# A change to a kernel

A Trainium2 kernel in raw Bass. Each change is traced through the code before it is run; then its result is given, and at the end why.

## The inputs

From the reference program:

~~~python
D_MODEL = 1024
BATCH = 1
SEQ = 512
DEPTH = 2
DEC_BATCH = 8
DEC_SEQ = 16
PAST_LEN = 256
CHUNK = 64
CONV_W = 4
EPS = 1e-6
SSD_HEADS = 16
SSD_HEAD_DIM = 64
SSD_INNER = SSD_HEADS * SSD_HEAD_DIM
SSD_GROUPS = 2
SSD_STATE = 64
SSD_CONV_DIM = SSD_INNER + 2 * SSD_GROUPS * SSD_STATE
LRU_WIDTH = 1024
LRU_BLOCKS = 16
LRU_BLOCK_DIM = LRU_WIDTH // LRU_BLOCKS
LRU_C = 8.0
PEER_HEADS = 8
PEER_KEYS = 128
PEER_EXPERTS = PEER_KEYS * PEER_KEYS
PEER_KEY_DIM = 256
PEER_TOPK = 16
PEER_BLOCK = 128
Z_END = SSD_INNER
XBC_END = Z_END + SSD_CONV_DIM
DT_END = XBC_END + SSD_HEADS
LX_END = DT_END + LRU_WIDTH
LY_END = LX_END + LRU_WIDTH
GS_END = LY_END + D_MODEL
IN_COLS = GS_END + D_MODEL
kernel_name = 'hybrid_ssd_rglru_peer_stream_step'
~~~

The reference program's inputs, by name, type and shape:

~~~text
x_prompt: float32 [1, 512, 1024]
x_sample: float32 [8, 16, 1024]
c_prompt: float32 [1, 1024]
c_sample: float32 [8, 1024]
state_ssd: float32 [2, 8, 16, 64, 64]
state_ssd_conv: float32 [2, 8, 3, 1280]
state_lru: float32 [2, 8, 1024]
state_lru_conv: float32 [2, 8, 3, 1024]
ln1_w: float32 [2, 1024]
ln2_w: float32 [2, 1024]
w_mod: float32 [2, 1024, 6144]
b_mod: float32 [2, 6144]
w_in: float32 [2, 1024, 6416]
ssd_conv_w: float32 [2, 4, 1280]
ssd_conv_b: float32 [2, 1280]
ssd_dt_bias: float32 [2, 16]
ssd_a_log: float32 [2, 16]
ssd_d: float32 [2, 16]
ssd_norm_w: float32 [2, 1024]
lru_conv_w: float32 [2, 4, 1024]
lru_conv_b: float32 [2, 1024]
lru_wa: float32 [2, 16, 64, 64]
lru_ba: float32 [2, 1024]
lru_wx: float32 [2, 16, 64, 64]
lru_bx: float32 [2, 1024]
lru_lambda: float32 [2, 1024]
w_br_ssd: float32 [2, 1024, 1024]
w_br_lru: float32 [2, 1024, 1024]
w_out: float32 [2, 1024, 1024]
peer_wq: float32 [2, 1024, 2048]
peer_k1: float32 [2, 128, 128]
peer_k2: float32 [2, 128, 128]
peer_u: float32 [2, 16384, 1024]
peer_v: float32 [2, 16384, 1024]
final_norm_w: float32 [1024]
~~~

## The kernel

This version passes the check below. Parts that the changes do not touch are left out, as marked.

~~~python
import concourse.bass as bass
from concourse import mybir
from contextlib import ExitStack
F32 = mybir.dt.float32
U32 = mybir.dt.uint32
ALU = mybir.AluOpType
ACT = mybir.ActivationFunctionType
AX = mybir.AxisListType
DEPTH, D, P = 2, 1024, 128
KT = D // P
H = P // 2
SEQ, STREAMS, SLEN = 512, 8, 16
TT = SEQ + STREAMS * SLEN
NT = TT // P
HEADS, HD, NS = 16, 64, 64
CONVC = D + 4 * NS
W = 4
HIST = W - 1
# ... lines 19 to 26 left out
Z0, X0, DT0, LX0, LY0, GS0, GL0 = 0, D, D + CONVC, D + CONVC + HEADS, 2 * D + CONVC + HEADS, 3 * D + CONVC + HEADS, \
    4 * D + CONVC + HEADS
NEG = -3.0e38
# ... lines 30 to 36 stand in the diff
OPENS = [LAYER.index(l) for l in range(DEPTH)]
ENDS = [OPENS[l] + len(GROUPS[l]) - 1 for l in range(DEPTH)]
STARTS = {LAYER[r] * NT + FIRST[r]: r for r in range(REGIONS)}
KEPT = {s: i for l in range(DEPTH) for i, s in enumerate(s for s in range(l * NT, l * NT + NT) if s not in STARTS)}
# ... lines 41 to 45 left out
N1_SQ = (0, 0, 1, 1, 2, 2, 3, 3)
N2_SQ = (2, 3, 4, 5, 6, 7, 8, 9)
# ... lines 48 to 54 stand in the diff
    b["OUT"] = b["M"] + 33
    b["Q"] = b["OUT"] + 18
    b["END"] = b["Q"] + 22
    return b
BASE = [bases(r) for r in range(REGIONS)]
# ... lines 60 to 66 stand in the diff
    return SHARE[max((BASE[r][name], name) for name in SHARE if BASE[r][name] <= i)[1]]
TAKE_OUT, TURN_OUT, ADD = (2, 3), (3, 5), (4, 6)
TURN_H, COPY_H = ((5, 6), (8, 11)), ((6, 7), (9, 12))
def around(s, p):
# ... lines 71 to 74 left out
    past = BLOCKS * s + block - 1 if i >= BLOCKS * (passes(s) - 1) and BLOCKS * s + block else None
    if s == 0 and i == BLOCKS:
# ... lines 77 to 83 stand in the diff
    fresh = [(0, p) for p in range(PAIRS)]
    for i in range(LENGTH[0]):
# ... lines 86 to 141 left out
    return sum(1 for u in range(s + 1) if same_group(u))
# ... lines 143 to 148 left out
def segment(s, u):
    i, place = divmod(u, length(s))
    h, block = divmod(i, BLOCKS)
# ... lines 152 to 161 stand in the diff
    ctx = ExitStack()
    with ctx:
        def sb(name, shape, dt=F32):
            return ctx.enter_context(nc.sbuf_tensor(name, shape, dt))
        def sem(name):
            return ctx.enter_context(nc.semaphore(name))
# ... lines 168 to 175 stand in the diff
        U = {n: sem("setup_" + n) for n in ("c", "exp", "ax", "vectors")}
        projected = sem("projected")
        S = {n: sem(n) for n in PER}
        E = {n: sem("peer_" + n) for n in ("ready", "spread", "dots", "gelu", "wgt", "diag", "used", "osb", "h_turned", "h_rows",
                                           "o_turned", "o_read", "exp_in", "exp_out")}
        F = {n: sem("final_" + n) for n in ("sq", "sum", "mean", "root", "y", "turned", "copied")}
        stepped = sem("dve_step")
        def at(name, n, i=0):
            return n * PER[name] + i + 1
# ... lines 185 to 206 left out
        blend = sb("blend", [P, P])
# ... lines 208 to 210 left out
        modE = sb("modE", [P, DEPTH, 6 * KT, 9])
# ... lines 212 to 215 left out
        after = [sb(f"after{s}", [P, P]) for s in range(2)]
# ... lines 217 to 221 left out
        tails = sb("tails", [P, 18, 27])
# ... lines 223 to 231 left out
        lruN = sb("lruN", [P, KT, 9])
        first8 = sb("first8", [P, 8])
        RM = 10624
        region = sb("region", [P, RM])
# ... lines 236 to 238 left out
        def room(lo, *shape):
            n = 1
            for s in shape:
                n *= s
            assert lo + n <= RM, (lo, n)
            v = region[:, lo:lo + n]
            if len(shape) == 2:
                return v.rearrange("p (a b) -> p a b", a=shape[0])
            if len(shape) == 3:
                return v.rearrange("p (a b c) -> p a b c", a=shape[0], b=shape[1])
            return v
        def b16(ap, n=SLEN):
            return ap.unsqueeze(len(ap.shape)).to_broadcast([*ap.shape, n])
# ... lines 252 to 258 left out
        def by_stream(v):
            return v.rearrange("p (b t) -> p b t", t=SLEN)
        class Layout:
            def __init__(self, r):
# ... lines 263 to 267 left out
                self.xbc = room(0, 10, N)
                self.gates = room(8 * N, 2, N)
                self.lx = room(10 * N, KT, N)
                self.mixed = room(18 * N, KT, N)
                self.m1 = room(26 * N, N)
                self.sq4 = room(0, 4, N)
                self.rs = room(4 * N, N)
                at = 10 * N
# ... lines 276 to 290 stand in the diff
                z = 18 * N
                self.zth, self.zsq, self.zt, self.zrs = room(z, 2, N), room(z + 2 * N, 2, N), room(z + 4 * N, N), room(z + 5 * N, N)
                self.lpad = room(24 * N, 2, self.pad + 1)
                self.lacc = room(24 * N + 2 * (self.pad + 1), self.pad + 1)
                self.lru = [room(18 * N + i * N, N) for i in range(8)]
                self.rec = room(26 * N, N)
                self.qT = room(10 * N, 2, 2, N)
            def streams(self, v):
                return v[:, HIST + self.PN:self.pad].rearrange("p (b t) -> p b t", b=STREAMS)
# ... lines 300 to 304 left out
        with nc.Block() as block:
            @block.sync
            def _(sp):
                n = 0
                def load(src, size=D):
                    nonlocal n
                    if n >= SLOTS:
                        sp.wait_ge(projected, n - SLOTS + 1)
                    sp.dma_start(wslot[:, n % SLOTS, 0:size], src).then_inc(wready[n % SLOTS], 16)
# ... lines 314 to 316 left out
                def mod_chunk(c):
                    if c >= 4:
                        sp.wait_ge(S["mod_main"], c - 3)
                    sp.dma_start(mod_slab[:, c % 4, :], a["w_modt"].rearrange("l c p k -> p (l c) k")[:, c, :]).then_inc(mod_in[c % 4], 16)
                sp.dma_start(xT[:], a["x_t"].rearrange("p (k t) -> p k t", k=KT)).then_inc(loaded["x"], 16)
                sp.dma_start(cin, a["c_t"].rearrange("p (k s) -> p k s", k=KT)).then_inc(loaded["c"], 16)
                sp.dma_start(vec[:], a["vectors"].rearrange("p (l c) -> p l c", l=DEPTH)).then_inc(loaded["vec"], 16)
                for c in range(4):
                    mod_chunk(c)
                def small_ones(l):
                    if l:
                        sp.wait_ge(S["dt_mm"], OPENS[l])
                        sp.wait_ge(S["xfill"], at("xfill", OPENS[l] - 1, 17))
                        sp.wait_ge(S["scores"], at("scores", OPENS[l] - 1, 7))
                    sp.dma_start(wdt[:], a["w_dt"].rearrange("p (l c) -> p l c", l=DEPTH)[:, l, :]).then_inc(loaded["wdt"], 16)
                    sp.dma_start(histT[:], a["histories"].rearrange("p (l j c) -> p l j c", l=DEPTH, j=18)[:, l, :, :]).then_inc(loaded["hist"], 16)
                    sp.dma_start(kT[:], a["keys"].rearrange("p (l i k) -> p l i k", l=DEPTH, i=2)[:, l, :, :]).then_inc(loaded["keys"], 16)
# ... lines 334 to 347 stand in the diff
                    if r == OPENS[l]:
                        small_ones(l)
# ... lines 350 to 426 left out
            def _(pe):
# ... lines 428 to 519 left out
                def ssd_tile(r, u, i):
# ... lines 521 to 541 left out
                    if i in (2, 3):
                        for q in (2 * i - 4, 2 * i - 3):
                            pe.wait_ge(*((S["ea"], at("ea", tt, q)) if i == 2 else (S["e"], at("e", tt, q - 2))))
                            pe.matmul(bank(5 + q % 2), after[s][:], heads4(q), start=True, stop=True).then_inc(S["seg"], 1)
                    if i in (4, 5):
                        q = i - 4
                        pe.wait_ge(S["w"], at("w", tt, q))
                        if q == 0:
                            pe.wait_ge(S["xdt"], at("xdt", tt))
# ... lines 551 to 557 left out
                        if not s:
                            rows = slice(64 * q, 64 * q + 64)
# ... lines 560 to 565 left out
                    if i == 5 and not s:
                        pe.wait_ge(S["xw"], at("xw", tt))
                        pe.wait_ge(S["btok"], at("btok", tt))
                        pe.wait_ge(S["e"], at("e", tt, 2))
                        for q in range(2):
                            last = pe.matmul(bank(5)[64 * q:64 * q + 64, :], lay.btok[:, q * NS:(q + 1) * NS],
                                             lay.xw[:, 8 * q:8 * q + 8, :].rearrange("p h c -> p (h c)"), start=True, stop=True)
                        last.then_inc(S["stadd"], 1)
# ... lines 574 to 590 stand in the diff
                        pe.wait_ge(S["dtax"], l + 1)
                        for j in range(8):
# ... lines 593 to 609 stand in the diff
                        last.then_inc(S["stout"], 1)
                def ssd_stage(r, i):
                    for u in range(COUNT[r]):
                        ssd_tile(r, u, i - 6 * u)
                def z_stage(r, i):
                    lay = G[r]
                    l = lay.l
                    if 0 <= i < 8:
# ... lines 618 to 621 left out
                        else:
                            pe.wait_ge(S["ys"], at("ys", l * 4 + lay.t + lay.nt - 1, i))
# ... lines 624 to 630 left out
                def lx_stage(r, i):
                    lay = G[r]
                    if 0 <= i < 8:
                        if i < 2:
                            pe.wait_ge(S["zg"], at("zg", r, 6 + i))
                        else:
                            pe.wait_ge(S["xfill"], at("xfill", r, 10 + i - 2))
# ... lines 638 to 841 left out
            def _(act):
                def norm(n, i, squares, mean):
# ... lines 844 to 858 left out
                    if mean + 3 <= i < mean + 7:
                        for k in (2 * (i - mean - 3), 2 * (i - mean - 3) + 1):
# ... lines 861 to 865 left out
                            act.activation(v, v, ACT.Identity, scale=modE[:, l, scale * KT + k, 0:1],
                                           bias=modE[:, l, shift * KT + k, 0:1]).then_inc(S["modulated"], 1)
                def modulation(c):
# ... lines 869 to 871 left out
                    if c == 12:
                        act.wait_ge(S["state"], at("state", 0, COUNT[0]))
                    act.activation(mod_row, bank(5), ACT.Copy).then_inc(S["mod_row"], 1)
                def fill(r, j, xpad):
# ... lines 876 to 879 left out
                    act.wait_ge(projected, POS[r, "X" if j < 10 else "LX"] + (j if j < 10 else j - 10) + 1)
                    if j % 10 >= 2 or j in (10, 11):
                        act.wait_ge(S["conved"], at("conved", r, j - 2))
                    if not lay.first:
                        act.activation(x[:, 0:HIST], carry[:, j, :], ACT.Copy)
# ... lines 885 to 893 stand in the diff
                        if i == 1 and lay.first:
                            act.wait_ge(S["zeroed"], at("zeroed", lay.l, 0))
                        elif i == 1 and lay.sample:
                            act.wait_ge(loaded["hist"], 16 * (lay.l + 1))
                        fill(r, i - 1, lay.xpad)
                    if 2 <= i < 12:
                        j = i - 2
                        act.wait_ge(S["conved"], at("conved", r, j))
                        if j >= 2:
# ... lines 903 to 910 stand in the diff
                        act.wait_ge(S["dt_ax"], r + 1)
                        n = lay.nt * HEADS
                        act.activation(spw[:, 0, 0:n], spw[:, 0, 0:n], ACT.Exp).then_inc(S["dt_ex"], 1)
                def ssd_tile(r, u, i):
# ... lines 915 to 918 left out
                    if i == 1:
                        act.wait_ge(S["front"], tt + 1)
                        if tt:
                            act.wait_ge(S["xw"], tt)
                            act.wait_ge(S["state"], at("state", l, t))
                        act.activation(ex[:], bank(7)[:, 0:48], ACT.Exp).then_inc(S["ex"], 1)
                    if i == 2:
                        for hh in range(2):
# ... lines 927 to 929 left out
                            act.activation(lay.ea[:, 4 * hh:4 * hh + 4, :].rearrange("p h q -> p (h q)"), bank(5 + hh), ACT.Exp)\
                               .then_inc(S["ea"], 1)
# ... lines 932 to 936 left out
                    if s:
                        dst = a["new_ssd_sample"].rearrange("l b (i hh) p n -> (hh p) l i b n", hh=2)
                        if i == 8:
                            act.wait_ge(S["dec"], l + 1)
# ... lines 941 to 947 stand in the diff
                            out = a["new_ssd_prompt"].rearrange("l o (q j hh) p n -> (hh p) (l o) q j n", q=2, hh=2)
# ... lines 949 to 959 stand in the diff
                def z_stage(r, i):
                    lay = G[r]
                    if 1 <= i < 9:
                        j = i - 1
                        act.wait_ge(projected, POS[r, "Z"] + j + 1)
                        if j >= 2:
                            act.wait_ge(S["zg"], at("zg", r, j - 2))
                        act.activation(lay.zth[:, j % 2, :], bank(3 + j % 2)[:, 0:lay.N], ACT.Tanh, scale=0.5).then_inc(S["zth"], 1)
                    if 2 <= i < 10:
# ... lines 969 to 972 left out
                        act.activation(lay.zsq[:, j % 2, :], lay.xbc[:, j, :], ACT.Square).then_inc(S["zsq"], 1)
# ... lines 974 to 976 left out
                def lx_stage(r, i):
                    lay = G[r]
# ... lines 979 to 984 stand in the diff
                def lru_stage(r, i):
# ... lines 986 to 992 left out
                    if 1 <= i < 9:
                        k = i - 1
                        R, I, Gl = (lay.lru[2 * n + k % 2] for n in (0, 1, 3))
                        if k >= 2:
                            act.wait_ge(S["lr_fin"], at("lr_fin", r, k - 2))
# ... lines 998 to 1000 left out
                        act.wait_ge(projected, POS[r, "LRU"] + 2 * k + 2)
                        act.activation(R, bank(5)[:, 0:lay.N], ACT.Tanh, scale=0.5, bias=vec[:, l, BA + k:BA + k + 1]).then_inc(S["gates_read"], 1)
                        act.activation(I, bank(6)[:, 0:lay.N], ACT.Tanh, scale=0.5, bias=vec[:, l, BX + k:BX + k + 1]).then_inc(S["gates_read"], 1)
                        act.wait_ge(S["gates_read"], at("gates_read", r, 2 * k))
                        act.activation(R, R, ACT.Tanh, scale=lamH[:, l, k:k + 1], bias=lamH[:, l, k:k + 1]).then_inc(S["lr_t"], 1)
                        act.activation(Gl, bank(3 + k % 2)[:, 0:lay.N], ACT.Gelu_apprx_tanh).then_inc(S["lr_g"], 1)
                def merge_stage(r, i):
                    lay = G[r]
                    l = lay.l
                    if 1 <= i < 33 and i % 2:
                        j, q = divmod(i - 1, 4)
                        q //= 2
                        act.wait_ge(projected, POS[r, "M"] + 4 * j + 2 * q + 1)
# ... lines 1014 to 1017 left out
                        act.activation(lay.gates[:, q, :], bank(3 + 2 * q)[:, 0:lay.N], ACT.Tanh, scale=0.5).then_inc(S["mg"], 1)
                    if lay.sample and 3 <= i < 17 and i % 2:
# ... lines 1020 to 1028 stand in the diff
                            name, lo, hi = (("conv", 0, 4), ("conv", 4, 8), ("conv", 8, 10), ("lconv", 0, 4), ("lconv", 4, 8))[n]
                            new_p, new_s = a["new_ssd_conv_prompt" if name == "conv" else "new_lru_conv_prompt"], \
                                a["new_ssd_conv_sample" if name == "conv" else "new_lru_conv_sample"]
                            w = (hi - lo) * P
                            act.dma_start(new_p.rearrange("l b w c -> (l b w) c")[l * 3:l * 3 + 3, lo * P:hi * P], rows[0:3, 0:w]).then_inc(written, 16)
                            act.dma_start(new_s.rearrange("l b w c -> (l b w) c")[l * 24:l * 24 + 24, lo * P:hi * P], rows[3:27, 0:w]).then_inc(written, 16)
                        else:
                            c = slice((n - 5) * 512, (n - 4) * 512)
                            act.dma_start(a["new_lru_prompt"].rearrange("l b c -> (l b) c")[l:l + 1, c], rows[0:1, :]).then_inc(written, 16)
                            act.dma_start(a["new_lru_sample"].rearrange("l b c -> (l b) c")[l * 8:l * 8 + 8, c], rows[1:9, :]).then_inc(written, 16)
                def q_stage(r, i):
                    lay = G[r]
                    l, s = lay.l, lay.l * NT + lay.t
                    if i == 1 and r == 0:
                        act.wait_ge(S["qturn"], 1)
                        for half in range(2):
                            act.activation(hrow[:, 0, half * 512:(half + 1) * 512], bank(5 + half), ACT.Copy).then_inc(E["h_rows"], 1)
                    if 1 <= i < 17:
                        n = i - 1
                        j, q = divmod(n, 2)
                        act.wait_ge(projected, POS[r, "Q"] + n + 1)
                        if j >= 2:
                            act.wait_ge(S["scores"], at("scores", r, j - 2))
                        act.activation(lay.qT[:, j % 2, q, :], bank(3 + q)[:, 0:lay.N], ACT.Copy).then_inc(S["q_taken"], 1)
# ... lines 1053 to 1061 left out
                def final(t, i):
# ... lines 1063 to 1076 left out
                    if i == 7:
                        act.wait_ge(F["copied"], 2 * t + 2)
                        dst = a["y_prompt"].rearrange("o (t p) d -> p (o t) d", p=P)[:, t, :] if t < 4 else a["y_sample"].rearrange("b t d -> (b t) d")
# ... lines 1080 to 1149 left out
                act.activation(negA[:], vec[:, :, ALOG:ALOG + HEADS], ACT.Exp).then_inc(U["exp"], 1)
# ... lines 1151 to 1158 left out
                for e, steps in PLAN:
                    for r, i in steps[:1]:
                        mix(r, i)
                    if e:
                        pair(*e)
# ... lines 1164 to 1171 stand in the diff
                def st(ins):
                    nonlocal steps_done
                    ins.then_inc(stepped, 1)
                    steps_done += 1
# ... lines 1176 to 1199 left out
                def norm(n, i, mean):
# ... lines 1201 to 1213 left out
                    if i == mean + 6 and lay.sample:
# ... lines 1215 to 1219 left out
                        dve.tensor_tensor(v, v, b16(modE[:, l, shift * KT:(shift + 1) * KT, 1:9]), ALU.add).then_inc(S["sampled"], 1)
                def modulation(c):
# ... lines 1222 to 1227 left out
                    if i in (3, 9):
                        v = modE[:, l, 4 * i - 4:4 * i + 4, :]
                        ln = LN1 if i == 3 else LN2
                        dve.scalar_tensor_tensor(v, v, 1.0, b16(vec[:, l, ln:ln + KT], 9), ALU.add, ALU.mult).then_inc(S["modset"], 1)
# ... lines 1232 to 1235 left out
                def convolve(r, j, xpad, acc):
# ... lines 1237 to 1240 left out
                    jj = j if j < 10 else j - 10
                    dve.wait_ge(S["xfill"], at("xfill", r, j))
                    if 2 <= j < 10:
                        dve.wait_ge(S["xth"], at("xth", r, j - 2))
# ... lines 1245 to 1247 left out
                    if j == 10 and lay.sample:
                        dve.wait_ge(S["sadd"], at("sadd", l, 7))
# ... lines 1250 to 1256 stand in the diff
                    w = lambda k: vec[:, l, wcol + k * n + jj:wcol + k * n + jj + 1]
                    st(dve.tensor_scalar(y, x[:, 0:NY], w(0), vec[:, l, bcol + jj:bcol + jj + 1], ALU.mult, ALU.add))
# ... lines 1259 to 1261 left out
                        settle()
                    if j < 10:
# ... lines 1264 to 1271 stand in the diff
                def x_stage(r, i):
                    lay = G[r]
                    l = lay.l
                    n = lay.nt * HEADS
                    v = dt[:, 0:lay.nt, :].rearrange("p t h -> p (t h)")
                    if i == 0 and lay.first:
                        dve.memset(lay.xpad[:, :, 0:HIST], 0.0).then_inc(S["zeroed"], 1)
                    if i == 1:
                        dve.wait_ge(S["dt_mm"], r + 1)
                        dve.tensor_tensor(dt[:, 0:lay.nt, :], bank(7)[:, 0:n].rearrange("p (t h) -> p t h", h=HEADS),
                                          vec[:, l, DTB:DTB + HEADS].unsqueeze(1).to_broadcast([P, lay.nt, HEADS]), ALU.add)\
# ... lines 1283 to 1287 left out
                    if 2 <= i < 12:
                        j = i - 2
# ... lines 1290 to 1297 stand in the diff
                    if i == 3:
                        dve.wait_ge(S["dt_ex"], r + 1)
                        softplus_out(v, n, v)
                        dve.tensor_tensor(dta[:, 0:lay.nt, :], dt[:, 0:lay.nt, :],
                                          negA[:, l:l + 1, :].to_broadcast([P, lay.nt, HEADS]), ALU.mult).then_inc(S["dt"], 1)
                def ssd_tile(r, u, i):
# ... lines 1304 to 1308 left out
                    ys = lay.xbc[:, 0:KT, tok]
                    if i == 0:
                        if t == 0:
                            dve.memset(stT[:], 0.0).then_inc(S["state"], 1)
                        if u == 0:
                            dve.wait_ge(S["dt"], r + 1)
                            dve.wait_ge(S["silued"], at("silued", r, 9))
                            if l and lay.first:
                                dve.wait_ge(written, 256)
# ... lines 1318 to 1321 left out
                    if i == 1:
                        dve.wait_ge(S["front"], tt + 1)
                        dve.tensor_tensor(lay.xdt, bank(3, 2).rearrange("p (h c) -> p h c", h=HEADS), b16(dt[:, u, :], HD), ALU.mult)\
                           .then_inc(S["xdt"], 1)
                        dve.wait_ge(S["ex"], tt + 1)
                        dve.tensor_copy(lay.btok, bank(7)[:, 384:512]).then_inc(S["btok"], 1)
                        dve.tensor_tensor(lay.cbm, bank(7)[:, 64:320].rearrange("p (g q) -> p g q", g=2),
                                          upto[s][:].unsqueeze(1).to_broadcast([P, 2, P]), ALU.mult).then_inc(S["cbm"], 1)
                    if i == 2:
                        dve.wait_ge(S["xdt"], tt + 1)
                        dve.tensor_tensor(lay.xw, lay.xdt, b16(ex[:, 16:32], HD), ALU.mult).then_inc(S["xw"], 1)
                        dve.wait_ge(S["ea"], at("ea", tt, 1))
                        dve.tensor_tensor(lay.ea, lay.ea, lay.xbc[:, 9:10, tok].to_broadcast([P, KT, P]), ALU.mult).then_inc(S["cw"], 1)
                        st(dve.tensor_tensor(ys, ys, b16(vec[:, l, DD:DD + KT], P), ALU.mult))
                    if i in (3, 4):
                        q = i - 3
                        dve.wait_ge(S["e"], at("e", tt, 2 * q + 1))
                        dve.wait_ge(S["cbm"], tt + 1)
                        v = lay.e[:, 8 * q:8 * q + 8, :]
                        dve.tensor_tensor(v, v, lay.cbm[:, q, :].unsqueeze(1).to_broadcast([P, 8, P]), ALU.mult).then_inc(S["w"], 1)
                    if i in (5, 6) and not s:
# ... lines 1343 to 1346 left out
                        dve.tensor_tensor(v, bank(3 + q).rearrange("p (k q) -> p k q", k=4), v, ALU.add).then_inc(S["ys"], 1)
                    if i == 6 and not s:
                        dve.wait_ge(S["state"], at("state", l, t))
                        for q in range(2):
                            rows = slice(64 * q, 64 * q + 64)
# ... lines 1352 to 1356 left out
                    if s and i == 6:
                        dve.wait_ge(S["y"], at("y", tt, 1))
                        dve.tensor_copy(lay.dtax, b16(dta[:, u, :], HD)).then_inc(S["dtax"], 1)
                        dve.wait_ge(S["btok"], tt + 1)
                        for q in range(2):
                            ins = dve.tensor_tensor(lay.bm[:, q, :].rearrange("p (b n) -> p b n", b=STREAMS),
# ... lines 1363 to 1379 stand in the diff
                            dve.tensor_tensor(v, v, bank(5 + j % 2).rearrange("p (b n) -> p b n", b=STREAMS), ALU.add).then_inc(S["sadded"], 1)
                def ssd_stage(r, i):
                    for u in range(COUNT[r]):
                        ssd_tile(r, u, i - 6 * u)
                def z_stage(r, i):
                    lay = G[r]
                    l = lay.l
                    if 1 <= i < 9:
                        j = i - 1
                        if j == 0:
                            dve.wait_ge(*((S["ysoff"], l + 1) if lay.sample else (S["ys"], at("ys", l * 4 + lay.t + lay.nt - 1, 1))))
# ... lines 1391 to 1395 left out
                        dve.tensor_tensor(lay.xbc[:, j, :], lay.xbc[:, j, :], lay.zt, ALU.mult).then_inc(S["zg"], 1)
# ... lines 1397 to 1407 left out
                def lx_stage(r, i):
                    lay = G[r]
                    if i == 0 and lay.first:
                        dve.memset(lay.lpad[:, :, 0:HIST], 0.0).then_inc(S["zeroed"], 1)
                    if 1 <= i < 9:
                        convolve(r, 10 + i - 1, lay.lpad, lay.lacc)
                def lru_stage(r, i):
                    lay = G[r]
                    l = lay.l
                    if 2 <= i < 10:
                        k = i - 2
                        A, X, Q, Gl = (lay.lru[2 * n + k % 2] for n in range(4))
                        settle()
                        dve.wait_ge(S["lr_root"], at("lr_root", r, k))
                        st(dve.tensor_tensor(X, X, Q, ALU.mult))
                        settle()
                        if not lay.first:
                            st(dve.scalar_tensor_tensor(X[:, 0:1], A[:, 0:1], hlast[:, k:k + 1], X[:, 0:1], ALU.mult, ALU.add))
# ... lines 1426 to 1432 stand in the diff
                            st(dve.memset(a0, 0.0))
                            settle()
# ... lines 1435 to 1442 stand in the diff
                        settle()
                        dve.tensor_tensor(lay.lx[:, k, :], Gl, Q, ALU.mult).then_inc(S["lr_fin"], 1)
                    if 1 <= i < 9:
                        k = i - 1
                        A, X, Q, Gl = (lay.lru[2 * n + k % 2] for n in range(4))
                        dve.wait_ge(S["lr_t"], at("lr_t", r, k))
                        st(dve.tensor_scalar(lay.rec, A, -1.0, 1.0, ALU.mult, ALU.add))
                        dve.tensor_scalar(Q, A, -1.0, 1e-30, ALU.mult, ALU.max).then_inc(S["lr_q"], 1)
# ... lines 1451 to 1454 left out
                        st(dve.scalar_tensor_tensor(A, A, 1.0, lay.rec, ALU.add, ALU.mult))
                        st(dve.tensor_tensor(X, X, lay.rec, ALU.mult))
                def merge_stage(r, i):
                    lay = G[r]
                    if 2 <= i < 33 and i % 4 == 2:
                        j = i // 4
                        dve.wait_ge(S["mg"], at("mg", r, 2 * j))
# ... lines 1462 to 1467 stand in the diff
                        m = lay.mixed[:, j, :]
                        dve.wait_ge(S["mg"], at("mg", r, 2 * j + 1))
                        dve.wait_ge(projected, POS[r, "M"] + 4 * j + 4)
# ... lines 1471 to 1473 left out
                        dve.tensor_tensor(m, m, lay.m1, ALU.add).then_inc(S["merged"], 1)
                def out_stage(r, i):
                    lay = G[r]
                    l = lay.l
                    if 1 <= i < 9:
                        k = i - 1
                        o = bank(3 + k % 2)
                        dve.wait_ge(projected, POS[r, "OUT"] + k + 1)
                        x = xT[:, k, lay.t0:lay.t0 + lay.PN]
                        ins = dve.scalar_tensor_tensor(x, o[:, 0:lay.PN], modE[:, l, 2 * KT + k, 0:1], x, ALU.mult, ALU.add)
                        if lay.sample:
# ... lines 1485 to 1491 stand in the diff
                def top16(src, work, vals, places, n):
# ... lines 1493 to 1751 left out
~~~

## The check

Each version is built for the chip and then run in the instruction-level simulator with its race detector on. The run must end, and the outputs must be finite and agree with the reference within bounds. A version can fail by a data race, a semaphore race, a deadlock, NaN or inf, wrong values, a read of memory that it has not written, or a refusal by the build. The simulator fills memory that was never written with NaN and refuses most reads of bytes that still belong to an earlier tile.

## Change 1, to the kernel above

~~~diff
--- before.py
+++ after.py
@@ -30,7 +30,7 @@
 RING = 8
 SLOTS = 4
 TILES_E = DEPTH * NT
-GROUPS = (((0, 2), (2, 1), (3, 2)), ((0, 2), (2, 1), (3, 2)))
+GROUPS = (((0, 2), (2, 1), (3, 2)), ((0, 3), (3, 2)))
 REGION = [(l, *group) for l in range(DEPTH) for group in GROUPS[l]]
 REGIONS = len(REGION)
 LAYER, FIRST, COUNT = zip(*REGION)
@@ -48,7 +48,7 @@
 def bases(r):
     b = {"N1": 0, "X": 12}
     b["S"] = b["X"] + 13
-    b["Z"] = b["S"] + 6 * COUNT[r] + (3 if r in ENDS else 1)
+    b["Z"] = b["S"] + 6 * COUNT[r] + (4 if r in ENDS else 1)
     b["LX"] = b["Z"] + 8
     b["LRU"] = b["LX"] + 9
     b["M"] = b["LRU"] + 8
@@ -60,7 +60,7 @@
 LENGTH = [BASE[r]["END"] for r in range(REGIONS)]
 FINAL = 8
 MOD_AT = {**{c: c for c in range(4)}, **{BASE[0]["X"] + c: 4 + c for c in range(8)}, **{BASE[0]["Z"] + c: 12 + c for c in range(12)}}
-SHARE = {"N1": 4, "X": 14, "S": 10, "Z": 18, "LX": 17, "LRU": 25, "M": 17, "OUT": 10, "Q": 24}
+SHARE = {"N1": 3, "X": 12, "S": 9, "Z": 12, "LX": 12, "LRU": 20, "M": 12, "OUT": 7, "Q": 22}
 def share(r, i):
     if r >= REGIONS:
         return 1
@@ -77,7 +77,7 @@
         past = None
     after = (s, (block + 1) % BLOCKS) if i + 1 < BLOCKS * passes(s) else (s + 1, 0) if s + 1 < TILES_E else None
     return past, after, place // 2
-SPANS = (None, (16, 95), (96, 184), (194, 304), (305, 394), (395, 502))
+SPANS = (None, (16, 80), (81, 185), (200, 317), (328, 509))
 def plan():
     out = []
     r, start = 0, BASE[0]["Q"] + 14
@@ -152,10 +152,12 @@
     return (i if s == 0 else 4 * BLOCKS // 2 + BLOCKS * (s - 1) + i), block, h * length(s) + place, place
 def spreads(s):
     return BLOCKS * BLOCKS * (s + 2)
+def state_slot(i):
+    return i % 2 if i < 8 else (i - 8) % 3
 def state_loads(l, i):
-    return sum(1 for u in range(DEPTH) for v in range(16) if (u, v) <= (l, i) and v % 5 == i % 5)
+    return sum(1 for u in range(DEPTH) for v in range(16) if (u, v) <= (l, i) and state_slot(v) == state_slot(i))
 def state_stores(l, j):
-    return sum(1 for u in range(DEPTH) for v in range(8) if (u, v) <= (l, j) and (8 + v) % 5 == (8 + j) % 5)
+    return sum(1 for u in range(DEPTH) for v in range(8) if (u, v) <= (l, j) and v % 3 == j % 3)
 def chosen(r):
     return PH * sum(COUNT[0:r])
 def build(nc, a):
@@ -168,8 +170,8 @@
         gathered = [sem(f"gathered_{n}") for n in range(RING)]
         wready = [sem(f"weight_ready_{s}") for s in range(SLOTS)]
         mod_in = [sem(f"mod_in_{s}") for s in range(4)]
-        state_in = [sem(f"state_in_{s}") for s in range(5)]
-        state_out = [sem(f"state_out_{s}") for s in range(5)]
+        state_in = [sem(f"state_in_{s}") for s in range(3)]
+        state_out = [sem(f"state_out_{s}") for s in range(3)]
         written = sem("written")
         loaded = {n: sem("loaded_" + n) for n in ("x", "vec", "c", "keys", "hist", "wdt")}
         consts = sem("consts")
@@ -276,15 +278,16 @@
                 self.e = room(at, HEADS, P)
                 self.bm = room(at, 2, STREAMS * NS)
                 self.dtax = room(at + 1024, HEADS, HD)
-                self.ea = room(at + 2048, KT, P)
-                self.xdt = room(at + 3072, HEADS, HD)
-                self.stout = room(at + 3584, 512)
-                self.cbm = room(at + 4096, 2, P)
-                self.btok = room(at + 4352, P)
-                self.xw = room(at + 4480, HEADS, HD)
+                low = 1024 if self.nt > 2 else 0
+                self.xw = room(at + (2048 if low else 4480), HEADS, HD)
+                self.ea = room(at + 2048 + low, KT, P)
+                self.xdt = room(at + 3072 + low, HEADS, HD)
+                self.cbm = room(at + 4096 + low, 2, P)
+                self.btok = room(at + 4352 + low, P)
+                self.stout = room(at + 1024, 512)
                 if self.sample:
-                    self.states = room(at + 5504, 5, 512)
-                    self.tail_rows = room(27 * N, 7, 512)
+                    self.states = (room(at + 5504, 512), room(at + 6016, 512), room(at + 1536, 512))
+                    self.tail_rows = room(22 * N, 3, 512)
                 self.xpad = room(10 * N, 2, self.pad + 1)
                 self.xacc = room(10 * N + 2 * (self.pad + 1), 2, self.pad + 1)
                 self.xth = room(10 * N + 4 * (self.pad + 1), 2, N)
@@ -334,14 +337,15 @@
                 def states(l):
                     lay = G[ENDS[l]]
                     for i in range(16):
-                        slot = i % 5
-                        if i >= 5:
-                            if i - 5 < 8:
-                                sp.wait_ge(S["yoff"], at("yoff", l, i - 5))
-                            else:
-                                sp.wait_ge(state_out[slot], 16 * state_stores(l, i - 13))
+                        slot = state_slot(i)
+                        if 2 <= i < 10:
+                            sp.wait_ge(S["yoff"], at("yoff", l, i - 2))
+                        elif i == 10:
+                            sp.wait_ge(S["dec"], l + 1)
+                        elif i > 10:
+                            sp.wait_ge(state_out[slot], 16 * state_stores(l, i - 11))
                         name = "states_t" if i < 8 else "states_n"
-                        sp.dma_start(lay.states[:, slot, :], a[name].rearrange("l i p c -> p (l i) c")[:, l * 8 + i % 8, :])\
+                        sp.dma_start(lay.states[slot], a[name].rearrange("l i p c -> p (l i) c")[:, l * 8 + i % 8, :])\
                           .then_inc(state_in[slot], 16)
                 for r in range(REGIONS):
                     l = LAYER[r]
@@ -574,17 +578,17 @@
                     if s:
                         stream_parts(l, lay, tt, i)
                 def stream_parts(l, lay, tt, i):
-                    if 5 <= i <= 7:
+                    if 5 <= i <= 8:
                         if i == 5:
                             pe.wait_ge(S["e"], at("e", tt, 3))
-                        for b in ((0, 1), (2, 3, 4), (5, 6, 7))[i - 5]:
-                            pe.wait_ge(state_in[b % 5], 16 * state_loads(l, b))
+                        for b in (2 * i - 10, 2 * i - 9):
+                            pe.wait_ge(state_in[b % 2], 16 * state_loads(l, b))
                             for j in range(8):
                                 po = 64 * (j % 2)
                                 for q in range(2):
                                     rows = slice(64 * q, 64 * q + 64)
                                     last = pe.matmul(bank(5 + q)[po:po + 64, j // 2 * P + b * SLEN:j // 2 * P + (b + 1) * SLEN],
-                                                     lay.states[rows, b % 5, j * HD:(j + 1) * HD],
+                                                     lay.states[b % 2][rows, j * HD:(j + 1) * HD],
                                                      lay.ea[rows, j, b * SLEN:(b + 1) * SLEN], start=True, stop=True)
                             last.then_inc(S["yoff"], 1)
                     if i == 7:
@@ -593,17 +597,17 @@
                             last = pe.matmul(bank(7)[:, j * 8:(j + 1) * 8], lay.dtax[:, 2 * j:2 * j + 2, :].rearrange("p h c -> p (h c)"),
                                              stream_of[:], start=True, stop=True)
                         last.then_inc(S["dec"], 1)
-                    if 9 <= i <= 12:
+                    if 10 <= i <= 13:
                         pe.wait_ge(S["bm"], l + 1)
                         pe.wait_ge(S["xw"], at("xw", tt))
-                        for j in (2 * i - 18, 2 * i - 17):
+                        for j in (2 * i - 20, 2 * i - 19):
                             if j < 2:
                                 pe.wait_ge(S["ysoff"], l + 1)
                             else:
                                 pe.wait_ge(S["sadded"], at("sadded", l, j - 2))
                             pe.matmul(bank(5 + j % 2), lay.xw[:, 2 * j:2 * j + 2, :].rearrange("p h c -> p (h c)"), lay.bm[:, j // 4, :],
                                       start=True, stop=True).then_inc(S["sadd"], 1)
-                    if i == 9:
+                    if i == 10:
                         pe.wait_ge(S["dece"], l + 1)
                         for j in range(4):
                             last = pe.transpose(bank(7)[:, j * P:(j + 1) * P], stT[:, j * P:(j + 1) * P], ident[:])
@@ -885,9 +889,9 @@
                     if not lay.sample:
                         act.activation(x[:, HIST:lay.pad], o[:, 0:lay.N], ACT.Copy).then_inc(S["xfill"], 1)
                         return
-                    act.activation(x[:, HIST:HIST + P], o[:, 0:P], ACT.Copy)
+                    act.activation(x[:, HIST:HIST + lay.PN], o[:, 0:lay.PN], ACT.Copy)
                     act.activation(lay.streams(x)[:, :, 0:HIST], histT[:, j, :].rearrange("p (b t) -> p b t", b=STREAMS), ACT.Copy)
-                    act.activation(lay.streams(x)[:, :, HIST:], by_stream(o[:, P:2 * P]), ACT.Copy).then_inc(S["xfill"], 1)
+                    act.activation(lay.streams(x)[:, :, HIST:], by_stream(o[:, lay.PN:lay.N]), ACT.Copy).then_inc(S["xfill"], 1)
                 def x_stage(r, i):
                     lay = G[r]
                     if 1 <= i < 11:
@@ -903,8 +907,8 @@
                             act.wait_ge(S["silued"], at("silued", r, j - 2))
                         y = lay.xacc[:, j % 2, :]
                         if lay.sample:
-                            act.activation(lay.xth[:, j % 2, 0:P], y[:, 0:P], ACT.Tanh)
-                            act.activation(by_stream(lay.xth[:, j % 2, P:2 * P]), lay.streams(y)[:, :, 0:SLEN], ACT.Tanh).then_inc(S["xth"], 1)
+                            act.activation(lay.xth[:, j % 2, 0:lay.PN], y[:, 0:lay.PN], ACT.Tanh)
+                            act.activation(by_stream(lay.xth[:, j % 2, lay.PN:lay.N]), lay.streams(y)[:, :, 0:SLEN], ACT.Tanh).then_inc(S["xth"], 1)
                         else:
                             act.activation(lay.xth[:, j % 2, :], y[:, 0:lay.N], ACT.Tanh).then_inc(S["xth"], 1)
                     if i == 2:
@@ -941,7 +945,7 @@
                             if l:
                                 act.wait_ge(S["sadded"], at("sadded", l - 1, 7))
                             act.activation(dece[:], bank(7)[:, 0:64], ACT.Exp).then_inc(S["dece"], 1)
-                        if i == 10:
+                        if i == 11:
                             act.wait_ge(S["stout"], l + 1)
                             act.activation(lay.stout, bank(7), ACT.Copy).then_inc(S["stcopy"], 1)
                             act.wait_ge(S["stcopy"], l + 1)
@@ -949,11 +953,11 @@
                             v = lay.stout.rearrange("p (j q n) -> p q j n", j=4, q=2)
                             for q in range(2):
                                 act.dma_start(out[:, l, q, :, :], v[:, q, :, :]).then_inc(written, 16)
-                        if 11 <= i <= 14:
-                            for j in (2 * i - 22, 2 * i - 21):
+                        if 12 <= i <= 15:
+                            for j in (2 * i - 24, 2 * i - 23):
                                 act.wait_ge(S["sadded"], at("sadded", l, j))
-                                act.dma_start(dst[:, l, j, :, :], lay.states[:, (8 + j) % 5, :].rearrange("p (b n) -> p b n", b=STREAMS))\
-                                   .then_inc(state_out[(8 + j) % 5], 16)
+                                act.dma_start(dst[:, l, j, :, :], lay.states[j % 3].rearrange("p (b n) -> p b n", b=STREAMS))\
+                                   .then_inc(state_out[j % 3], 16)
                 def ssd_stage(r, i):
                     for u in range(COUNT[r]):
                         ssd_tile(r, u, i - 6 * u)
@@ -979,6 +983,8 @@
                     if 1 <= i < 9:
                         if i == 1 and lay.sample:
                             act.wait_ge(written, lay.l * 256 + 32)
+                            for j in range(5, 8):
+                                act.wait_ge(state_out[j % 3], 16 * state_stores(lay.l, j))
                         elif i == 1 and lay.first:
                             act.wait_ge(S["zeroed"], at("zeroed", lay.l, 1))
                         fill(r, 10 + i - 1, lay.lpad)
@@ -1020,9 +1026,10 @@
                         n = (i - 3) // 2
                         act.wait_ge(S["tail_t"], at("tail_t", l, n))
                         if n == 0:
-                            for j in range(3, 8):
-                                act.wait_ge(state_out[(8 + j) % 5], 16 * state_stores(l, j))
-                        rows = lay.tail_rows[0:27, n, :] if n < 5 else lay.tail_rows[0:9, n, :]
+                            act.wait_ge(S["lr_fin"], at("lr_fin", r, 7))
+                        elif n >= 3:
+                            act.wait_ge(written, l * 256 + 32 + 32 * n)
+                        rows = lay.tail_rows[0:27, n % 3, :] if n < 5 else lay.tail_rows[0:9, n % 3, :]
                         act.activation(rows, bank(7)[0:27 if n < 5 else 9, :], ACT.Copy).then_inc(S["tail_c"], 1)
                         act.wait_ge(S["tail_c"], at("tail_c", l, n))
                         if n < 5:
@@ -1164,8 +1171,8 @@
                     for r, i in steps[1:]:
                         mix(r, i)
                 act.wait_ge(written, WRITTEN + 16 * NT)
-                for slot in range(5):
-                    act.wait_ge(state_out[slot], 16 * sum(1 for l in range(DEPTH) for j in range(8) if (8 + j) % 5 == slot))
+                for slot in range(3):
+                    act.wait_ge(state_out[slot], 16 * state_stores(DEPTH - 1, 6 + slot if slot < 2 else 5))
             @block.vector
             def _(dve):
                 steps_done = 0
@@ -1250,7 +1257,7 @@
                     x = xpad[:, j % 2, :]
                     y = acc[:, j % 2, 0:NY] if j < 10 else acc[:, 0:NY]
                     if lay.sample:
-                        st(dve.tensor_copy(tails[:, j, 0:HIST], x[:, P:P + HIST]))
+                        st(dve.tensor_copy(tails[:, j, 0:HIST], x[:, lay.PN:lay.PN + HIST]))
                         st(dve.tensor_copy(tails[:, j, HIST:27].rearrange("p (b t) -> p b t", b=STREAMS), lay.streams(x)[:, :, SLEN:]))
                     else:
                         st(dve.tensor_copy(carry[:, j, :], x[:, lay.N:lay.N + HIST]))
@@ -1264,8 +1271,8 @@
                         dve.scalar_tensor_tensor(y, x[:, HIST:HIST + NY], w(3), y, ALU.mult, ALU.add).then_inc(S["conved"], 1)
                     elif lay.sample:
                         ys = lay.streams(acc)[:, :, 0:SLEN]
-                        st(dve.scalar_tensor_tensor(lay.lx[:, jj, 0:P], x[:, HIST:HIST + P], w(3), y[:, 0:P], ALU.mult, ALU.add))
-                        dve.scalar_tensor_tensor(by_stream(lay.lx[:, jj, P:2 * P]), lay.streams(x)[:, :, HIST:], w(3), ys,
+                        st(dve.scalar_tensor_tensor(lay.lx[:, jj, 0:lay.PN], x[:, HIST:HIST + lay.PN], w(3), y[:, 0:lay.PN], ALU.mult, ALU.add))
+                        dve.scalar_tensor_tensor(by_stream(lay.lx[:, jj, lay.PN:lay.N]), lay.streams(x)[:, :, HIST:], w(3), ys,
                                                  ALU.mult, ALU.add).then_inc(S["conved"], 1)
                     else:
                         dve.scalar_tensor_tensor(lay.lx[:, jj, :], x[:, HIST:HIST + NY], w(3), y, ALU.mult, ALU.add).then_inc(S["conved"], 1)
@@ -1290,8 +1297,8 @@
                         y, th = lay.xacc[:, j % 2, :], lay.xth[:, j % 2, :]
                         dve.wait_ge(S["xth"], at("xth", r, j))
                         if lay.sample:
-                            st(dve.scalar_tensor_tensor(lay.xbc[:, j, 0:P], th[:, 0:P], 1.0, y[:, 0:P], ALU.add, ALU.mult))
-                            dve.scalar_tensor_tensor(by_stream(lay.xbc[:, j, P:2 * P]), by_stream(th[:, P:2 * P]), 1.0,
+                            st(dve.scalar_tensor_tensor(lay.xbc[:, j, 0:lay.PN], th[:, 0:lay.PN], 1.0, y[:, 0:lay.PN], ALU.add, ALU.mult))
+                            dve.scalar_tensor_tensor(by_stream(lay.xbc[:, j, lay.PN:lay.N]), by_stream(th[:, lay.PN:lay.N]), 1.0,
                                                      lay.streams(y)[:, :, 0:SLEN], ALU.add, ALU.mult).then_inc(S["silued"], 1)
                         else:
                             dve.scalar_tensor_tensor(lay.xbc[:, j, :], th, 1.0, y[:, 0:lay.N], ALU.add, ALU.mult).then_inc(S["silued"], 1)
@@ -1363,17 +1370,17 @@
                                                     lay.btok[:, q * NS:(q + 1) * NS].unsqueeze(1).to_broadcast([P, STREAMS, NS]),
                                                     b16(stream_of[:], NS), ALU.mult)
                         ins.then_inc(S["bm"], 1)
-                    if s and i == 8:
+                    if s and i == 9:
                         settle()
                         dve.wait_ge(S["yoff"], at("yoff", l, 7))
                         st(dve.tensor_tensor(ys, bank(3, 2).rearrange("p (k q) -> p k q", k=KT), ys, ALU.add))
                         settle()
                         dve.tensor_tensor(ys, bank(5, 2).rearrange("p (k q) -> p k q", k=KT), ys, ALU.add).then_inc(S["ysoff"], 1)
-                    if s and 10 <= i <= 13:
+                    if s and 11 <= i <= 14:
                         dve.wait_ge(S["dece"], l + 1)
-                        for j in (2 * i - 20, 2 * i - 19):
-                            v = lay.states[:, (8 + j) % 5, :].rearrange("p (b n) -> p b n", b=STREAMS)
-                            dve.wait_ge(state_in[(8 + j) % 5], 16 * state_loads(l, 8 + j))
+                        for j in (2 * i - 22, 2 * i - 21):
+                            v = lay.states[j % 3].rearrange("p (b n) -> p b n", b=STREAMS)
+                            dve.wait_ge(state_in[j % 3], 16 * state_loads(l, 8 + j))
                             st(dve.tensor_tensor(v, v, b16(dece[:, 8 * j:8 * j + 8], NS), ALU.mult))
                             settle()
                             dve.wait_ge(S["sadd"], at("sadd", l, j))
@@ -1426,7 +1433,7 @@
                             settle()
                         if lay.sample:
                             h0 = vec[:, l, H0:H0 + 64].rearrange("p (b k) -> p b k", k=KT)[:, :, k:k + 1]
-                            a0, x0 = (by_stream(v)[:, 8:16, 0:1] for v in (A, X))
+                            a0, x0 = (by_stream(v[:, lay.PN:lay.N])[:, :, 0:1] for v in (A, X))
                             st(dve.tensor_tensor(first8[:].unsqueeze(2), a0, h0, ALU.mult))
                             settle()
                             st(dve.tensor_tensor(x0, x0, first8[:].unsqueeze(2), ALU.add))
@@ -1435,8 +1442,8 @@
                         st(dve.tensor_tensor_scan(Q, A, X, 0.0, ALU.mult, ALU.add))
                         settle()
                         if lay.sample:
-                            st(dve.tensor_copy(lruN[:, k:k + 1, 1:9], by_stream(Q)[:, 8:16, SLEN - 1:SLEN].rearrange("p b o -> p o b")))
-                            st(dve.tensor_copy(lruN[:, k:k + 1, 0:1], Q[:, P - 1:P].unsqueeze(1)))
+                            st(dve.tensor_copy(lruN[:, k:k + 1, 1:9], by_stream(Q[:, lay.PN:lay.N])[:, :, SLEN - 1:SLEN].rearrange("p b o -> p o b")))
+                            st(dve.tensor_copy(lruN[:, k:k + 1, 0:1], Q[:, lay.PN - 1:lay.PN].unsqueeze(1)))
                         else:
                             st(dve.tensor_copy(hlast[:, k:k + 1], Q[:, lay.N - 1:lay.N]))
                         dve.wait_ge(S["lr_g"], at("lr_g", r, k))
@@ -1462,6 +1469,8 @@
                         dve.wait_ge(projected, POS[r, "M"] + 4 * j + 2)
                         if j:
                             dve.wait_ge(S["merged"], at("merged", r, j - 1))
+                        if lay.sample and j == 4:
+                            dve.wait_ge(written, (lay.l + 1) * 256)
                         dve.scalar_tensor_tensor(lay.m1, lay.gates[:, 0, :], 1.0, bank(4)[:, 0:lay.N], ALU.add, ALU.mult).then_inc(S["m1"], 1)
                     if 4 <= i < 33 and i % 4 == 0:
                         j = i // 4 - 1
@@ -1485,7 +1494,7 @@
                             if k:
                                 dve.wait_ge(S["x_new"], at("x_new", r, k - 1))
                             x = xT[:, k, SEQ:TT]
-                            st(dve.tensor_tensor(by_stream(blend[:]), by_stream(o[:, P:2 * P]), b16(modE[:, l, 2 * KT + k, 1:9]), ALU.mult))
+                            st(dve.tensor_tensor(by_stream(blend[:]), by_stream(o[:, lay.PN:lay.N]), b16(modE[:, l, 2 * KT + k, 1:9]), ALU.mult))
                             settle()
                             ins = dve.tensor_tensor(x, x, blend[:], ALU.add)
                         ins.then_inc(S["x_new"], 1)
~~~

### Trace

1. Hunks in order.
- GROUPS: layer 1 becomes (0,3),(3,2), so there are five regions and one has N=384.
- bases: the ending S grows by 4.
- SHARE and SPANS: new schedule numbers.
- state_slot, state_loads, state_stores: ring of five becomes two slots for loads 0..7 and three for 8..15.
- Semaphores: three state_in and three state_out.
- Layout: xw, ea, xdt, cbm, btok shift when nt>2. stout moves to at+1024, states become three pieces, and tail_rows becomes three rows at 22*N.
- SP states(): new waits.
- PE, ACT and DVE ssd steps: i moves by one, two streams per step.
- ACT fill and tanh, DVE convolve, silu, scan and out: P becomes lay.PN.
- ACT lx_stage: state_out waits.
- ACT merge_stage: lr_fin wait, written wait, row n % 3.
- ACT tail wait: three slots.
- DVE merge_stage: wait on written at j=4.

2. P to PN. The sample group is (3,2) in both layers, one prompt tile and one sample tile. N=256 and PN=128, so `o[:, lay.PN:lay.N]` is the old `o[:, P:2 * P]`. For the scan, `by_stream(v[:, lay.PN:lay.N])` gives eight blocks, the old 8:16. No change of bytes.

3. Room for N=384. at=3840. e takes 3840..5888, xw 5888..6912, ea 6912..7936, xdt 7936..8960, cbm 8960..9216, btok 9216..9344. mixed is 6912..9984 and m1 9984..10368, below RM=10624. No two of the live ssd buffers meet, and the room assertion holds.

4. Room for the sample region, N=256, at=2560. e is 2560..4608, bm 2560..3584, dtax 3584..4608, stout 3584..4096, states[2] 4096..4608, states[0] 8064..8576, states[1] 8576..9088. Does load 10 overwrite dtax or e too early? It waits `sp.wait_ge(S["dec"], l + 1)`, and dec comes from the last matmul that reads dtax, itself written after y. stout is copied after the stout increment, which follows dece and thus dec. Both are ordered.

5. State ring. Loads 0 and 1 are free. Load 2 waits yoff 0, load 8 (slot 0) waits yoff 6, load 9 (slot 1) waits yoff 7, each the last reader of its slot. Load 11 (slot 0) waits store 0, load 13 (slot 2) store 2, load 15 (slot 1) store 4. Slot 0 sees loads 0, 2, 4, 6, 8, 11, 14: seven per layer, and state_loads(0,8)=5 matches. One transfer at a time is in flight per semaphore, so a full count is meaningful. The last stores are j=5, 6, 7 in slots 2, 0, 1; the lx_stage waits and the final waits name exactly those. The ring closes.

6. Steps by one. yoff now runs at PE i=5..8, two streams each; ysoff on DVE at 9; sadd at 10..13, sadded at 11..14, stores at 12..15. Each consumer follows its producer in stage number or by semaphore. Z starts at local step 10 of the second tile, when bank 3 and 4 readers at step 9 are already in program order. No cycle is visible.

7. Counts on written. Per layer: stout gives 2*16=32, seven tails give 7*32=224, total 256. For n=3 the wait is l*256+32+96=128 above the layer base, exactly everything issued so far, so tails 0..2 have landed before slot 0 is reused. n=6 waits 224, also the full sum issued. Not ambiguous.

8. Where do the new tail rows lie? `self.tail_rows = room(22 * N, 3, 512)` covers 5632..7168. Slot 0 is 5632..6144 and slot 1 is 6144..6656, which are mixed[4..7]. Slot 2 is 6656..7168. Old tail_rows began at 27*N=6912. Now `self.m1 = room(26 * N, N)` is 6656..6912, the first half of slot 2. rec lies there also, and lru under slots 0 and 1, but the new lr_fin wait covers them. The question is what separates m1 from slot 2.

9. m1 by hand. DVE writes m1 at i=2, 6, 10, 14 for j=0, 1, 2, 3, and reads it in `dve.tensor_tensor(m, m, lay.m1, ALU.add)` at i=4, 8, 12, 16. ACT writes tail n at i=3+2n: n=2 at i=7, n=5 at i=13, both with n % 3 = 2. The n=2 copy `act.activation(rows, bank(7)[0:27 ...])` puts 512 columns on partitions 0..26, over all 256 columns of m1.

10. Do waits order them? The printed ones before the n=2 copy are tail_t and, from n=0, lr_fin 7, which says only that the LRU ended. DVE at i=6 waits mg 2, projected and merged 0; mg 2 comes from ACT at i=5, before the copy. DVE's m1 read at i=8 waits mg 3, which ACT increments at i=7 above the tail copy. So the add for j=1 may run beside or after the ACT write, and nothing printed on DVE waits for tail_c.

11. Does `if lay.sample and j == 4: dve.wait_ge(written, ...)` close it? It stands at i=18. It protects mixed[4] onward, first written at i=20, but j=1, 2, 3 of m1 have passed.

12. Could a left-out line help? Lines 1014 to 1017 guard the gates rows, and PE's tail transposes are left out. Even if those ordered the copy after merged 1, the n=2 store is a DMA reading rows 0:27, columns 0:256, exactly m1. DVE's m1 write for j=2 at i=10 needs mg 4, which ACT gives at the top of i=9, before its n=3 wait on written. So the DMA read and the DVE write still have no order among printed lines. DMA completion is known only from its full semaphore count, as the Trainium skill's DMA page states.

13. The schedule constants SHARE and SPANS feed plan(), mostly left out; no verdict is drawn from them. The new N=384 region reaches 10368, over states[0] and [1], while the SP call that issues states(1) is left out; that is a possible second clash only.

14. Weighing. Certain on the printed lines in both layers: ACT's tail copy and its DMA share m1's bytes with DVE writes and reads, unordered, at merge steps 7 to 10. Wrong merged values or wrong conv tails could follow, but the race detector meets the overlap first. The forecast is a data race in the first sample region's merge.

Verdict before the run: it fails with a data race (chance of passing: 6 in 100).

### Result

The version failed with a data race.

~~~text
RaceCondition: Single-core race (core 0)
WRITE(region) without proper synchronization with prior op WRITE(region) which is DVE instruction #2169, but this WRITE is only synchronized with DVE instructions through #2168.
Prior Instruction I-33163 : DVE TensorScalarPtr wait:S[merged]>=17 out=[dt.float32@region_set+6656:[[10624, 128], [1, 256]]] in=[dt.float32@region_set+2048:[[10624, 128], [1, 256]], 1, dt.float32@psum_set+2048:[[4096, 128], [1, 256]]] op0=AluOpType.add reverse0=False op1=AluOpType.mult reverse1=False apply_transpose=False is_tensor_scalar_addr=False is_scalar_tensor_tensor=True is_tensor_tensor_scan=False negate_second_output=False  update:S[m1]++1
Current Instruction I-23820 : ACT Activation wait:S[tail_t]>=3 out=[dt.float32@region_set+6656:[[10624, 27], [1, 512]]] in=[dt.float32@psum_set+3584:[[4096, 27], [1, 512]], 0, 1, 0] func=ActivationFunctionType.Copy  update:S[tail_c]++1
~~~

## Trying a fix

Steps 9 and 10 found it. `merged>=17` is region 2's m1 write for j=1, `tail_t>=3` is layer 0's n=2 copy, and both start at 6656. The repair tried takes slot 2 off m1; 27 * N clears m1 and mixed, for all tail copies and DMAs.

~~~diff
--- before.py
+++ after.py
@@ -288,5 +288,5 @@
                 if self.sample:
                     self.states = (room(at + 5504, 512), room(at + 6016, 512), room(at + 1536, 512))
-                    self.tail_rows = room(22 * N, 3, 512)
+                    self.tail_rows = room(27 * N, 3, 512)
                 self.xpad = room(10 * N, 2, self.pad + 1)
                 self.xacc = room(10 * N + 2 * (self.pad + 1), 2, self.pad + 1)
~~~

Three rows now cover 6912..8448, past m1. They meet btok, xw and lacc's end, which the lr_fin wait covers, and states[0], whose last stores lx_stage awaits. The kept wait on written at j=4 lands every tail before region 3 reuses these bytes for ea. No count changes. The remaining risk is a second fault hidden behind this one: the N=384 region spans states[0] and states[1], the call of states(1) is left out, and so are the schedule and the sizes of some buffers. Chance of passing: 66 in 100.

The patched version passed the check.

The passing run confirms that moving the rows off m1 removes the race, and shows no second fault in the simulator; the patched version was not run on a chip. The patch cures the fault, adds no wait and keeps three rows. It gives up the compact placement at 22 * N: the rows end at 8448, not 7168. The wait on `written` at j=4 no longer protects mixed. That it orders region 3's ACT write of ea rests partly on left-out lines. The rows now also meet `states[0]`, and that layer 1's loads there come after the tail stores rests on the left-out call of states(1).

## Why change 1 failed

The rule is the check's own: two accesses to the same bytes by different engines or by a DMA, at least one of them a write, must be ordered. Here both are writes. Before the change no wait was needed here, because `m1` ended at 27*N and the tail rows began there.

A chip would be exposed too: the Trainium skill's architecture page calls the engines independent processors and unsynchronised access to the same memory a real hazard. The tail copy could overwrite `m1` before its add, and DVE could overwrite rows that the store DMA still reads.

The trace in hindsight. Steps 8 to 10 decided it. Step 1's "the ending S grows by 4" is false: the addend goes from 3 to 4, so it grows by 1. Step 10's list of printed waits is also short: ACT's wait on `projected` at merge step 7 is printed too, and the message shows that it does not cover the write. Step 10 follows the j=1 add, while the message pairs the j=1 write with the n=2 copy. Step 6 leaned on program order for bank 3 and 4 readers, but program order does not order DVE's reads against PE's writes, and part of PE's z waits is left out. Step 13's end of the N=384 region is 12 columns short: `lpad` and `lacc` start at 24*N=9216 and hold three rows of pad+1=388, so the region reaches 10380, not 10368. Step 13's doubt about states(1) rested on a left-out call; the patched version keeps that layout, and its pass settles it for the simulator only.

To carry over. When a scratch buffer's base moves inside a hand-laid shared region, compute each slot's range, compare it with every buffer whose accesses may still be pending, in the same stage or another, and check that accesses to shared bytes are ordered. A wait that guards the next use of one neighbour (here `mixed` from j=4) does not guard another (`m1` from j=1).
